# A change to a kernel

A Trainium2 kernel in raw Bass. Each change is traced through the code before it is run; then its result is given, and at the end why.

## The inputs

From the reference program:

~~~python
D_MODEL = 1024
BATCH = 1
SEQ = 256
DEPTH = 1
D_MIX = D_MODEL
HG_WIDTH = D_MIX // 2
HG_DK = 128
HG_DV = 128
HG_HEADS = HG_WIDTH // HG_DV
HG_CHUNK = 64
NSA_WIDTH = D_MIX - HG_WIDTH
NSA_DH = 64
NSA_HEADS = NSA_WIDTH // NSA_DH
NSA_KV_HEADS = 2
NSA_GROUP = NSA_HEADS // NSA_KV_HEADS
CMP_LEN = 32
CMP_STRIDE = 16
SLC_LEN = 64
SLC_TOPK = 16
WIN = 512
Q_BLOCK = 128
PLE_DIM = 256
PEER_HEADS = 8
PEER_NKEYS = 128
PEER_N = PEER_NKEYS * PEER_NKEYS
PEER_DKEY = 256
PEER_TOPK = 16
PEER_TOKEN_BLOCK = 128
EPS = 1e-6
KV_WIDTH = NSA_KV_HEADS * NSA_DH
SPLIT_SIZES = (HG_WIDTH, HG_WIDTH, HG_WIDTH, HG_WIDTH, NSA_WIDTH,
               KV_WIDTH, KV_WIDTH, KV_WIDTH, KV_WIDTH, KV_WIDTH, KV_WIDTH, 3 * NSA_HEADS)
SPLIT_POINTS = tuple(int(v) for v in np.cumsum(SPLIT_SIZES)[:-1])
D_IN = int(sum(SPLIT_SIZES))
DEPTH_2 = 2
SB_HEADS = 8
SB_HEAD_DIM = 64
SB_WIDTH = SB_HEADS * SB_HEAD_DIM
RET_HEADS = 4
RET_HEAD_DIM = 128
RET_WIDTH = RET_HEADS * RET_HEAD_DIM
def setup_inputs(seed=0):
    out = dict(first_inputs(seed))
    for name, value in second_inputs(seed + 1).items():
        if name != "x":
            out[name + "_2"] = value
    return out
def setup_inputs(seed=0):
    import zlib
    import numpy as np
    out = dict(_drawn_inputs(seed))
    spreads = {}
    factors = {'hg_lb_logits': 4.315,
     'hg_out_norm': 3.004,
     'nsa_q_norm': 2.741,
     'nsa_k_norm': 2.976,
     'ple_gate_norm': 8.0,
     'sb_q_gain_2': 8.0,
     'sb_k_gain_2': 8.0,
     'ret_out_gain_2': 7.243,
     'gla_b_alpha_2': 3.708,
     'gla_out_gain_2': 7.808,
     'ffn_norm_g_2': 3.412,
     'ffn_conv_b_2': 8.0}
    for name, (base, spread) in spreads.items():
        noise = np.random.default_rng([zlib.crc32(name.encode()), seed]).standard_normal(out[name].shape)
        drawn = base * np.exp(spread * noise) if base else spread * noise
        out[name] = __import__('jax').numpy.asarray(drawn.astype(out[name].dtype))
    for name, factor in factors.items():
        out[name] = (out[name] * factor).astype(out[name].dtype)
    return out
~~~

## The kernel

This version passes the check below. Parts that the changes do not touch are left out, as marked.

~~~python
from contextlib import ExitStack
import numpy as np
import concourse.bass as bass
from concourse import mybir
F32 = mybir.dt.float32
U32 = mybir.dt.uint32
F32R = mybir.dt.float32r
I32 = mybir.dt.int32
ALU = mybir.AluOpType
ACT = mybir.ActivationFunctionType
X = mybir.AxisListType.X
P = 128
T, D = 256, 1024
TT, KD = T // P, D // P
EPS = 1e-6
# ... lines 16 to 22 stand in the diff
CMP_LEN, CMP_STRIDE = 32, 16
NCMP = (T - CMP_LEN) // CMP_STRIDE + 1
PH, NK, TOPK = 8, 128, 16
PAIRS = PH * TOPK
# ... lines 27 to 44 left out
FCH = FT // 2
FHALF = 2048
FUNITS = 3 * FCH
HQ, HF, HI, HGT, NQ, NKC, NVC, NKS, NVS, NKW, NVW, NGATE, D_IN1 = (
    0, 512, 1024, 1536, 2048, 2560, 2688, 2816, 2944, 3072, 3200, 3328, 3352)
RING = 3
G_MIX, G_LB, FIRST_ROWS = 0, 8, 16
G_OUT1, G_PLE, G_MIX2, G_FFN2, G_OUT2, G_OUT3 = 16, 24, (32, 40), (48, 56), 64, 72
# ... lines 53 to 55 left out
C_COLS = {}
# ... lines 57 to 65 left out
def shape_constants():
    c = np.zeros((P, C_WIDTH), np.float32)
    def put(name, a):
        lo, hi = C_COLS[name]
# ... lines 70 to 105 left out
CHUNK_AT = {}
# ... lines 107 to 109 left out
def bank_plan():
    used, plan, turn = [0, 0], [], 0
    for name, c in CHUNKS:
        if name.startswith("down") or name in ("w_out", "peer_wq"):
            plan.append((OWN, tuple(used)))
        elif name == "ple_proj":
# ... lines 116 to 119 left out
            used[turn] += 1
            turn = 1 - turn
    return plan
PLAN = bank_plan()
# ... lines 124 to 134 stand in the diff
                home[len(units)] = places[name][at]
                units.append((CHUNK_AT[name] + n, half))
                at += 1
# ... lines 138 to 143 stand in the diff
ROOTS = ["mix1", "nsa_qk", "hg", "kc", "nsa_o0", "peer0", "nsa_o1", "peer1", "ple", "mix2a", "sbqk", "ret", "ffn2a", "mix2b", "gla", "ffn2b"]
TURNS = ["mix1", "ple", "mix2a", "out2", "ffn2a", "mix2b", "out3", "ffn2b"]
TILE_TURNS = [("out1", 0), ("peer", 0), ("out1", 1), ("peer", 1)]
TILE_BANK = {("out1", 0): 2, ("peer", 0): 2, ("out1", 1): 0, ("peer", 1): 2}
TURN_GAIN = {"mix1": G_MIX, "out1": G_OUT1, "peer": None, "ple": G_PLE, "mix2a": G_MIX2[0], "out2": G_OUT2,
             "ffn2a": G_FFN2[0], "mix2b": G_MIX2[1], "out3": G_OUT3, "ffn2b": G_FFN2[1]}
BY_CHUNK = {"mix2a": None, "ffn2a": "even_w_out", "ffn2b": "odd_w_out"}
NORMS = ["mix1", "peer0", "peer1", "ple", "mix2a", "ffn2a", "mix2b", "ffn2b"]
N_ROW_DMAS = 24
def two_blocks(nc, a, consts, out):
    with ExitStack() as ctx:
        def sb(name, shape, dt=F32):
            return ctx.enter_context(nc.sbuf_tensor(name, shape, dt))
        def sem(name):
            return ctx.enter_context(nc.semaphore(name))
        h = sb("h", [P, TT, D])
        with ExitStack() as rounded:
            m_lo, m_hi = (rounded.enter_context(nc.sbuf_tensor(n_, [P, KD, T], F32R)) for n_ in ("m_lo", "m_hi"))
# ... lines 162 to 172 stand in the diff
                ("mixed", [P, TT, D]),
                ("proj", [P, 7168]),
                ("arena", [P, 8, 1024]),
                ("k2tok", [P, TT, HH * DK]),
                ("state", [P, 3, HH * GLA_DV]),
                ("wX", [P, 4096])))
        w_hi = [sb(f"w_hi{j}", [P, FHALF], F32R) for j in range(2)]
        w_lo = [sb(f"w_lo{j}", [P, FHALF], F32R) for j in range(2)]
# ... lines 181 to 185 left out
            lo_ring = rounded.enter_context(nc.sbuf_tensor("lo_ring", [P, RING, 4096], F32R))
# ... lines 187 to 191 left out
        gcol = sb("gcol", [P, 96])
# ... lines 193 to 215 left out
        ps = ctx.enter_context(nc.psum_tensor("ps", [P, 8, 512], F32))
        psf = ps[:].rearrange("p b n -> p (b n)")
# ... lines 218 to 222 left out
        def grid(ap, b, c):
            return ap.rearrange("p (b c) -> p b c", b=b, c=c)
        def tokens(lo, n, tt=None):
# ... lines 226 to 230 left out
        vblock = state[0:NH * NCMP, 0, 512:1024].rearrange("p (h d) -> p h d", h=NH)
        pc = state[:, 1, 512:512 + TT * NH * NCMP].rearrange("p (t n) -> p t n", t=TT)
        pcT = state[0:NH * NCMP, 2, 512:512 + TT * P].rearrange("p (t n) -> p t n", t=TT)
        p_raw, pT = grid(proj[:, 6144:6656], TT, T), grid(proj[:, 6656:7168], 2, T)
        rows = mixed[:].rearrange("p a n -> p (a n)")
        g_rows, cw_rows, pe_rows = rows[:, 0:P], grid(rows[:, P:3 * P], 2, P), grid(rows[:, 3 * P:5 * P], 2, P)
        first_rows = rows[0:FIRST_ROWS, 5 * P:6 * P]
        w1 = wX[:].rearrange("p (k l m) -> p k l m", k=2, l=CMP_LEN)
        keys_raw, keysT = grid(wX[:, 0:2048], 16, P), grid(wX[:, 2048:4096], 16, P)
        ple = grid(wX[:, 0:2048], TT, D)
        xT_rows = xT[:].rearrange("p (t a) n -> p t (a n)", t=TT)
        v_slots = [mixed[:, 0, :], mixed[:, 1, :], xT_rows[:, 0, :], xT_rows[:, 1, :],
# ... lines 243 to 249 stand in the diff
            "gain_in", "ident_in", "consts_in", "first_in", "rows_blank", "rows_in", "w1_in", "small_in", "keys_in", "p_in"))
        x_in = [sem(f"x_in{tt}") for tt in range(TT)]
        chunk_loaded = [sem(f"chunk_loaded{i}") for i in range(RING)]
        chunk_done = sem("chunk_done")
        pair_read = [sem("pair_read0"), sem("pair_read1")]
        cols_turned, cols_ready = sem("cols_turned"), sem("cols_ready")
        h_ready, ss_ready, var_ready, std_ready = map(sem, ("h_ready", "ss_ready", "var_ready", "std_ready"))
        tile_src, tile_turned, xT_low, xT_high = map(sem, ("tile_src", "tile_turned", "xT_low", "xT_high"))
        wo_done, res_added, q_done, q_read = map(sem, ("wo_done", "res_added", "q_done", "q_read"))
        src_ready, src1_ready, turn_done, xT_dve, xT_act, rstd_ready = map(sem, (
            "src_ready", "src1_ready", "turn_done", "xT_dve", "xT_act", "rstd_ready"))
        dve_chain, act_chain = map(sem, ("dve_chain", "act_chain"))
        lb_in, lb_exp = sem("lb_in"), sem("lb_exp")
        sig_ready = sem("sig_ready")
        cl_forget, cl_log, cl_diff, cl_exp, cl_ready = map(sem, ("cl_forget", "cl_log", "cl_diff", "cl_exp", "cl_ready"))
        cl_a_done, cl_a_ready, cl_k2_turned, cl_k2_ready = map(sem, (
            "cl_a_done", "cl_a_ready", "cl_k2_turned", "cl_k2_ready"))
        cl_add_done, cl_state_ready, cl_o_done, cl_o_read = map(sem, (
            "cl_add_done", "cl_state_ready", "cl_o_done", "cl_o_read"))
        qk_ready, qk_turned, qk_read = map(sem, ("qk_ready", "qk_turned", "qk_read"))
        blk_ready, hid_done, hid_ready, kvc_done, kvc_ready = map(sem, (
            "blk_ready", "hid_done", "hid_ready", "kvc_done", "kvc_ready"))
        kcd_ready, kc_turned, kcT_ready, vb_done, vb_ready = map(sem, (
            "kcd_ready", "kc_turned", "kcT_ready", "vb_done", "vb_ready"))
        cs_done, cs_shift, cs_exp, pc_ready, pc_turned, pcT_ready, oc_done = map(sem, (
            "cs_done", "cs_shift", "cs_exp", "pc_ready", "pc_turned", "pcT_ready", "oc_done"))
        s_done, s_shift, s_exp, p_turned, pT_ready, pv_done, o_read = map(sem, (
            "s_done", "s_shift", "s_exp", "p_turned", "pT_ready", "pv_done", "o_read"))
        keys_turned, keysT_ready, sk_done, sk_read, ple_turned, pleT_ready = map(sem, (
            "keys_turned", "keysT_ready", "sk_done", "sk_read", "ple_turned", "pleT_ready"))
        best_exp, idx_ready, dots_done, gelu_done, weights_ready = map(sem, (
            "best_exp", "idx_ready", "dots_done", "gelu_done", "weights_ready"))
        u_landed, v_landed = ([sem(f"{side}_landed{i}") for i in range(GATHER_SLOTS)] for side in "uv")
        u_used, v_pe_used, v_dve_used, diag_ready, token_ready = map(sem, (
            "u_used", "v_pe_used", "v_dve_used", "diag_ready", "token_ready"))
        sb_z, sb_l, sb_sp, sb_suf, sb_t, sb_w, sb_wm, sb_o, ret_s, ret_d, ret_o = map(sem, (
# ... lines 286 to 292 stand in the diff
        weights = {}
        for name in ("w_in", "w_out", "peer_wq", "ple_gate_w", "even_w_in", "even_w_out", "odd_w_in", "odd_w_out"):
            src = a[name if name in a else name + "_2"]
            weights[name] = src[0].rearrange("(k p) n -> p k n", p=P)
# ... lines 297 to 299 left out
        def unit_scores(u):
            return proj[:, 2048 + 512 * u:2048 + 512 * (u + 1)]
        def token_tile(tt):
            return psf[:, 512 * TOKEN_BANK[tt]:512 * TOKEN_BANK[tt] + D]
# ... lines 304 to 307 left out
        def product_slot(i):
            name, c = CHUNKS[i]
            n = chunk_width(name, c)
            return slot(i)[:, 0:KD * n].rearrange("p (k n) -> p k n", k=KD)
        def mix_weights(j):
            i, half = MIX_UNITS[j]
            name, c = CHUNKS[i]
            n = chunk_width(name, c)
            if MIX_HOME[j][0] == "key":
                place_ = (slice(0, KD), slice(0, n))
            elif by_features_chunk(i):
                place_ = (slice(0, KD), slice(half * n // 2, (half + 1) * n // 2))
            else:
                place_ = (slice(half * KD // 2, (half + 1) * KD // 2), slice(0, n))
            w, lo = (t[:, i % RING, 0:KD * n].rearrange("p (k n) -> p k n", k=KD)[:, place_[0], place_[1]] for t in (ring, lo_ring))
            kind, at = MIX_HOME[j]
            if kind == "proj":
# ... lines 325 to 331 stand in the diff
        def by_features_chunk(i):
            return CHUNK_AT["odd_w_in"] <= i < CHUNK_AT["odd_w_in"] + 3
        def mix_free(j):
            i, half = MIX_UNITS[j]
            if half == 0 and MIX_HOME[j][0] != "key":
                return mix_done, sum(1 for i_, half_ in MIX_UNITS[:j + 1] if half_ == 0 and MIX_HOME[MIX_AT[i_, 0]][0] != "key")
            return chunk_done, i + 1
        def unit_weights(j):
            layer, k = j // FUNITS, j % FUNITS
            if k < 2 * FCH:
                i, lo = CHUNK_AT[f"up{layer}"] + k // 2, FHALF * (k % 2)
# ... lines 343 to 362 left out
        def _(sp):
            for tt in range(TT):
                sp.dma_start(h[:, tt, :], a["x"][0, tt * P:(tt + 1) * P, :]).then_inc(x_in[tt], 16)
            for i, (name, c) in enumerate(CHUNKS):
                if i >= RING:
                    sp.wait_ge(chunk_done, i - RING + 1)
                if name == "ple_proj":
                    dst, src = slot(i)[:, 0:2048].rearrange("p (k n) -> p k n", k=2), a["ple_proj"][0].rearrange("(k p) n -> p k n", p=P)
                    sp.dma_start(dst, src).then_inc(chunk_loaded[i % RING], 16)
                elif name.startswith("up"):
                    dst = slot(i).rearrange("p (u k n) -> p u k n", u=2, k=KD)
                    sp.dma_start(dst, weights[name][:, :, :, 256 * c:256 * c + 256].rearrange("p k u n -> p u k n")).then_inc(chunk_loaded[i % RING], 16)
                elif name.startswith("down"):
                    dst = slot(i)[:, 0:2048].rearrange("p (k n) -> p k n", k=2)
                    sp.dma_start(dst, weights[name][:, 2 * c:2 * c + 2, :]).then_inc(chunk_loaded[i % RING], 16)
                else:
                    n = chunk_width(name, c)
                    sp.dma_start(product_slot(i), weights[name][:, :, 512 * c:512 * c + n]).then_inc(chunk_loaded[i % RING], 16)
# ... lines 381 to 384 left out
        def _(pe):
            mm = nc.tensor.matmul
            def turn(name):
# ... lines 388 to 390 left out
                if name in NORMS:
                    pe.wait_ge(src1_ready, [m for m in NORMS if not m.startswith("peer")].index(name) + 1)
                for b in range(4):
# ... lines 394 to 397 left out
                    last.then_inc(turn_done, 1)
# ... lines 399 to 408 left out
            def tile_ready(name, tt, k):
                if k % 4 == 0:
                    pe.wait_ge((xT_low, xT_high)[k // 4], TILE_TURNS.index((name, tt)) + 1)
# ... lines 412 to 419 left out
            def begin(i):
                turn_, used = PLAN[i]
                pe.wait_ge(chunk_loaded[i % RING], 16 * (i // RING + 1))
# ... lines 423 to 425 left out
            def by_tokens(i, lo, n, col0):
                w = product_slot(i)
                for tt in range(TT):
                    o = psf[:, 1024 * PLAN[i][0] + 512 * tt + col0:][:, 0:n]
# ... lines 430 to 433 left out
            def by_features(i, tiles, m=P):
                w = product_slot(i)
                for j in range(tiles):
                    o = psf[0:m, 1024 * PLAN[i][0] + T * j:][:, 0:T]
                    for k in range(KD):
# ... lines 439 to 445 stand in the diff
                pe.wait_ge(mix_lo, j + 1)
                features, key = by_features_chunk(i), MIX_HOME[j][0] == "key"
                for tile in range(1 if key else 2):
                    for step, (w, x_) in enumerate(((hi, m_hi), (lo, m_hi), (hi, m_lo))):
                        if step not in steps:
                            continue
                        if i == MIX_FIRST[turn_name] and step == 2:
                            pe.wait_ge(m_lo_ready, MIX_TURNS.index(turn_name) + 1)
                        for k in range(lo.shape[1]):
                            if features:
                                x_ready(k)
                                m = min(P, w.shape[2])
                                o = psf[0:m, 1024 * PLAN[i][0] + T * (2 * half + tile):][:, 0:T]
                                last = mm(o, w[:, k, tile * P:tile * P + m], x_[:, k, :], start=(step == k == 0), stop=(step == 2 and k == KD - 1))
                            else:
                                k_ = half * KD // 2 + k
                                x_ready(k_)
# ... lines 463 to 469 stand in the diff
                if i in MIX_FIRST.values() and not by_features_chunk(i):
                    for steps in ((0, 1), (2,)):
                        for half in range(2):
                            split_unit(i, half, steps, steps == (2,))
                else:
                    for half in range(2 if (i, 1) in MIX_AT else 1):
                        split_unit(i, half, (0, 1, 2), True)
            def chunk_products(n, q1, k1, k2):
                pe.wait_ge(cl_ready, n + 1)
                for hd in range(HH):
                    for tt in range(TT):
                        for cc in range(2):
                            at = slice(tt * P + cc * CH, tt * P + cc * CH + CH)
# ... lines 483 to 515 left out
            def head_turns(n, src, count, bank0):
                for j in range(count):
# ... lines 518 to 520 left out
                    if j % 2:
                        last.then_inc(qk_turned, 1)
# ... lines 523 to 528 left out
            for c in range(7):
# ... lines 530 to 541 left out
                last.then_inc(chunk_done, 1)
# ... lines 543 to 553 left out
            for side in (0, 1):
                pe.wait_ge(pair_read[side], PLAN[i0 + 7][1][side])
# ... lines 556 to 589 left out
            pe.wait_ge(qk_read, 4)
            qT, kT = grid(block(2), 4, T), block(6).rearrange("p (a g t) -> p a g t", a=2, g=NG)
            def half(hd):
# ... lines 593 to 646 left out
            def tile_out(tt, steps=()):
                i1 = CHUNK_AT["w_out"]
                at = slice(tt * P, (tt + 1) * P)
                for c in range(2):
                    begin(i1 + c)
                    for k in range(KD):
# ... lines 653 to 655 left out
                        if k == KD - 1:
                            last.then_inc(chunk_done if tt else wo_done, 1)
                        if (c, k) in steps:
                            attention_step(steps[c, k])
            def tile_query(c, tt, bank):
# ... lines 661 to 668 left out
                last.then_inc(chunk_done if tt else q_done, 1)
            def both_queries(c, bank):
# ... lines 671 to 676 left out
                last.then_inc(chunk_done, 1)
# ... lines 678 to 730 left out
            last.then_inc(chunk_done, 1)
# ... lines 732 to 748 left out
            for c in range(2):
                split_product(CHUNK_AT["ple_gate_w"] + c)
            filler(4, 6)
            turn("mix2a")
            i1 = CHUNK_AT["even_w_in"]
# ... lines 754 to 760 stand in the diff
            def sticks(u):
                at = slice(DH * (u % 2), DH * (u % 2) + DH)
                mm(ps[:, 4 + u % 2, 0:T], skT[at, u // 2, 0:P], sqT[at, u // 2, :], start=True, stop=True)
                mm(ps[:, 4 + u % 2, T:T + P], skT[at, u // 2, P:T], sqT[at, u // 2, P:T], start=True, stop=True).then_inc(sb_z, 1)
# ... lines 765 to 784 left out
            def head_step(i):
                if i >= 2:
                    stuck(i - 2)
                if i < NH:
                    suffixes(i)
                if i + 2 < NH:
                    sticks(i + 2)
            free = 1 - PLAN[i1 + 6][0]
            def rope_turns(kind):
                pe.wait_ge(qk_ready, 3 + kind)
                if kind == 0:
                    pe.wait_ge(pair_read[free], PLAN[i1 + 7][1][free])
                else:
                    pe.wait_ge(qk_read, 9)
                for j in range(HH):
                    for tt in range(TT):
# ... lines 801 to 825 stand in the diff
                    if i < 2:
                        pe.wait_ge(qk_read, 10)
                    else:
                        pe.wait_ge(ret_d, i - 1)
                    o = psf[:, 1024 * free + 512 * (i % 2):][:, 0:T + P]
                    mm(o[:, 0:T], rT[:, 4 + i, 0:P], rT[:, i, :], start=True, stop=True)
                    mm(o[:, T:T + P], rT[:, 4 + i, P:T], rT[:, i, P:T], start=True, stop=True).then_inc(ret_s, 1)
                if i >= 1:
# ... lines 834 to 836 left out
                    v_ = [tokens(2560 + u * DK, DK, tt) for tt in range(TT)]
                    mm(ps[:, 4, u * DK:(u + 1) * DK], d_[:, 0:P], v_[0], start=True, stop=True)
                    mm(ps[:, 5, u * DK:(u + 1) * DK], d_[:, P:T], v_[0], start=True, stop=False)
                    mm(ps[:, 5, u * DK:(u + 1) * DK], d_[:, T:T + P], v_[1], start=False, stop=True).then_inc(ret_o, 1)
# ... lines 841 to 847 left out
            def conv_ffn(layer):
# ... lines 849 to 851 left out
                for c in range(FCH):
                    begin(i1 + c)
                    for u in range(2):
                        j = FUNITS * layer + 2 * c + u
                        hi, lo = (w[:].rearrange("p (k n) -> p k n", k=KD) for w in unit_split(j))
# ... lines 857 to 864 left out
                        last.then_inc(unit_done if u == 0 else chunk_done, 1)
                i1 = CHUNK_AT[f"down{layer}"]
                for c in range(FCH):
                    begin(i1 + c)
                    pe.wait_ge(hidden_ready, layer * FCH + c + 1)
                    hi, lo = (w[:].rearrange("p (k n) -> p k n", k=2) for w in unit_split(FUNITS * layer + 2 * FCH + c))
# ... lines 871 to 876 left out
                    last.then_inc(chunk_done, 1)
# ... lines 878 to 883 left out
            adds, outs = [[4, 7], [5, 6], [4, 7]], [[4, 5], [6, 7]]
# ... lines 885 to 913 left out
        def _(act):
# ... lines 915 to 936 left out
            def scaled(name):
                k = ROOTS.index(name)
                act.wait_ge(rstd_ready, k + 1)
                do(hn[:, 1, :], h[:, 1, :], ACT.Copy, scale=rstd[:, k, 1:2]).then_inc(src1_ready, 1)
# ... lines 941 to 944 left out
            def turn(name):
                n, g = TURNS.index(name), TURN_GAIN[name]
                for b in (1, 3):
                    act.wait_ge(turn_done, 4 * n + b + 1)
                    for k in (2 * b, 2 * b + 1):
                        col = G_ONE if g is None else g + k
                        last = do(turned_to(name)[:, k, :], ps[:, 4 + b, (k % 2) * T:(k % 2 + 1) * T], ACT.Copy,
                                  scale=gcol[:, col:col + 1])
                    last.then_inc(xT_act, 1)
            def mix_cast(j, *first):
                i, home = MIX_UNITS[j][0], MIX_HOME[j]
                act.wait_ge(chunk_loaded[i % RING], 16 * (i // RING + 1))
                before = [j_ for j_ in range(j) if MIX_HOME[j_] == home]
                if before:
                    act.wait_ge(*mix_free(before[-1]))
                for wait in first:
                    act.wait_ge(*wait)
                w, _, hi = mix_weights(j)
                if MIX_HOME[j][0] == "proj":
                    w = w.rearrange("p (t k) n -> p t k n", t=TT)
                do(hi, w, ACT.Copy).then_inc(mix_hi, 1)
            def chunk(i):
                act.wait_ge(chunk_done, i + 1)
                return pair(PLAN[i][0]).rearrange("p (t n) -> p t n", t=TT)
            def copy_tokens(i, col, n=512):
                src = chunk(i)
                do(tokens(col, n), src[:, :, 0:n], ACT.Copy).then_inc(pair_read[PLAN[i][0]], 1)
# ... lines 972 to 983 left out
            def keys_to_tokens(n):
                for tt in range(TT):
                    act.wait_ge(cl_k2_turned, 2 * n + tt + 1)
                    do(k2tok[:, tt, :], ps[:, 5 + tt, :], ACT.Copy).then_inc(cl_k2_ready, 1)
            lo, hi = C_COLS["ident"]
            act.dma_start(cst[:, lo:hi], consts[:, lo:hi]).then_inc(ident_in, 16)
            act.dma_start(first_rows[G_MIX:G_MIX + KD, :], a["mix_norm"][0].rearrange("(r c) -> r c", c=P)).then_inc(first_in, 16)
            act.dma_start(first_rows[G_LB:G_LB + 2 * HH, :], a["hg_lb_logits"].rearrange("l (r c) -> (l r) c", c=P)).then_inc(first_in, 16)
            act.dma_start(cst[:, hi:C_WIDTH], consts[:, hi:C_WIDTH]).then_inc(consts_in, 16)
# ... lines 993 to 999 left out
            act.wait_ge(chunk_done, i0 + 1)
            do(block(0), pair(PLAN[i0][0]), ACT.Sigmoid).then_inc(sig_ready, 1)
            act.wait_ge(chunk_done, i0 + 2)
            do(block(1), pair(PLAN[i0 + 1][0]), ACT.Sigmoid).then_inc(sig_ready, 1)
# ... lines 1004 to 1013 left out
            do(tokens(NKS, T), src[:, 1, :].rearrange("p (t n) -> p t n", t=TT), ACT.Copy).then_inc(pair_read[PLAN[i0 + 5][0]], 1)
            src = chunk(i0 + 6)
            do(gates[:], src[:, :, T:T + 24], ACT.Sigmoid)
            do(tokens(NKW, T), src[:, :, 0:T], ACT.Copy).then_inc(pair_read[PLAN[i0 + 6][0]], 1)
# ... lines 1018 to 1020 left out
            for b, g in enumerate((G_NQ, G_NQ, G_KS, G_KW)):
                act.wait_ge(qk_turned, b + 1)
                dst = block(2)[:, 512 * b:512 * b + 512] if b < 2 else block(6)[:, 512 * (b - 2):512 * (b - 1)]
                do(dst, ps[:, 4 + b, :], ACT.Copy, scale=gcol[:, g:g + 1]).then_inc(qk_read, 1)
# ... lines 1025 to 1039 left out
            def tile_square(tt, c):
                act.wait_ge(res_added, 2 * tt + c + 1)
                at = slice(512 * c, 512 * c + 512)
# ... lines 1043 to 1045 left out
            def tile_turn(name, tt, halves):
                n, bank, g = TILE_TURNS.index((name, tt)), TILE_BANK[name, tt], TURN_GAIN[name]
                for half_ in halves:
                    act.wait_ge(tile_turned, 2 * n + half_ + 1)
                    for k in range(4 * half_, 4 * half_ + 4):
                        col = G_ONE if g is None else g + k
                        last = do(xT[:, k, tt * P:(tt + 1) * P], ps[:, bank + half_, k % 4 * P:(k % 4 + 1) * P], ACT.Copy,
                                  scale=gcol[:, col:col + 1])
                    last.then_inc((xT_low, xT_high)[half_], 1)
            def weights_copied(u):
                nk = (u // NH + 1) * P
                act.wait_ge(p_turned, u + 1)
                do(block(3)[:, (u % 2) * 512:][:, 0:512].rearrange("p (a n) -> p a n", a=2)[:, :, 0:nk],
                   ps[:, 6 + u % 2, :].rearrange("p (a n) -> p a n", a=2)[:, :, 0:nk], ACT.Copy).then_inc(pT_ready, 1)
            def query(c, src, tiles=slice(0, TT)):
                if tiles == slice(0, 1):
                    act.wait_ge(q_done, c + 1)
                else:
                    act.wait_ge(chunk_done, CHUNK_AT["peer_wq"] + c + 1)
                dst = proj[:, (c % 2) * 1024:(c % 2 + 1) * 1024].rearrange("p (j t n) -> p j t n", j=2 * HPAIR, t=TT)[:, :, tiles, :]
                do(dst, src.rearrange("p (j t n) -> p j t n", j=2 * HPAIR, n=P), ACT.Copy).then_inc(q_read, 1)
            def scores_out(u):
                place_ = SK_ORDER.index(u)
                act.wait_ge(sk_done, place_ + 1)
                do(unit_scores(u), ps[:, 4 + place_ % SCORE_BANKS, :], ACT.Copy).then_inc(sk_read, 1)
            def token_copied(tt):
                act.wait_ge(tile_src, TILE_TURNS.index(("peer", tt)) + 1)
                if tt == 0:
                    act.wait_ge(keysT_ready, 1)
                else:
                    act.wait_ge(pair_read[1], PLAN[CHUNK_AT["ple_proj"] + 1][1][1])
                do(token_tile(tt), hn[:, tt, :], ACT.Copy).then_inc(token_ready, 1)
# ... lines 1078 to 1093 left out
            do(wX[:, 2048:4096], psf[:, 2048:4096], ACT.Copy).then_inc(keysT_ready, 1)
# ... lines 1095 to 1114 left out
            do(pT.rearrange("p k t -> p (k t)"), ps[:, 0, :], ACT.Copy).then_inc(pleT_ready, 1)
            act.wait_ge(chunk_done, CHUNK_AT["ple_proj"] + 1)
            for side in (0, 1):
                do(ple[:, side, :], pair(side), ACT.Copy).then_inc(pair_read[side], 1)
# ... lines 1119 to 1129 left out
            for u in range(UNITS):
                for b in range(UROWS):
# ... lines 1132 to 1139 left out
                    if v_on_pe(u, b):
# ... lines 1141 to 1144 left out
                        do(diags[n % DIAGS], ident, ACT.Copy, scale=gatew[:, u * UROWS + b:u * UROWS + b + 1]).then_inc(diag_ready, 1)
# ... lines 1146 to 1150 left out
            even = MIX_AT[CHUNK_AT["even_w_in"], 0]
            mix_cast(even)
            mix_cast(even + 1)
            for c in range(2):
                act.wait_ge(chunk_done, i1 + c + 1)
                do(proj[:, c * 1024:(c + 1) * 1024], pair(PLAN[i1 + c][0]), ACT.Sigmoid).then_inc(pair_read[PLAN[i1 + c][0]], 1)
                if c == 0:
                    mix_cast(even + 2)
                    mix_cast(even + 3)
            squares("mix2a")
            root("mix2a", TT)
            scaled("mix2a")
# ... lines 1163 to 1176 stand in the diff
                act.wait_ge(qk_turned, 4 + b + 1)
                do(block(b // 2)[:, 512 * (b % 2):512 * (b % 2) + 512], ps[:, 4 + b, :], ACT.Copy,
                   scale=gcol[:, g:g + 1]).then_inc(qk_read, 1)
            W = T + P
            free = 1 - PLAN[i1 + 6][0]
            outs = MIX_AT[CHUNK_AT["even_w_out"], 0]
            chain = 0
            for i in range(NH + 1):
                if i < NH:
# ... lines 1186 to 1192 left out
                    do(e, e, ACT.Exp, scale=-1.0).then_inc(act_chain, 1)
# ... lines 1194 to 1198 left out
                    act.wait_ge(sb_t, u + 1)
                    if u >= 2:
                        act.wait_ge(sb_o, u - 1)
                    do(block(6 + u % 2)[:, W:2 * W], block(4 + u % 2)[:, W:2 * W], ACT.Exp).then_inc(sb_w, 1)
# ... lines 1203 to 1216 stand in the diff
            do(block(5)[:, 0:512], ps[:, 4, :], ACT.Square).then_inc(ret_sq, 1)
            act.wait_ge(ret_gated, 1)
            do(block(5)[:, 512:1024], ps[:, 5, :], ACT.Square).then_inc(ret_sq, 1)
            root("ret", TT * HH)
            turn("out2")
            def conv_ffn(layer):
                name, j = "ffn2" + "ab"[layer], FUNITS * layer
                act.wait_ge(chunk_done, CHUNK_AT[("even_w_out", "odd_w_out")[layer]] + 1)
# ... lines 1225 to 1230 left out
                for c in range(FCH):
# ... lines 1232 to 1237 left out
                    do(g_hi[:, 2 * c:2 * c + 2, :], e, ACT.Copy).then_inc(g_hi_ready, 1)
                for k in range(2 * FCH + 2, FUNITS):
                    cast(j + k)
            def cast(j):
                i, w = unit_weights(j)
                act.wait_ge(chunk_loaded[i % RING], 16 * (i // RING + 1))
# ... lines 1244 to 1246 left out
                do(w_hi[j % 2][:], w, ACT.Copy).then_inc(hi_ready, 1)
# ... lines 1248 to 1258 left out
            act.wait_ge(chunk_done, i1 + 1)
            do(gaT[:], pair(PLAN[i1][0])[0:16, 0:T], ACT.Copy).then_inc(pair_read[PLAN[i1][0]], 1)
            mix_cast(odd + 4)
            act.wait_ge(chunk_done, i1 + 2)
            do(block(0), pair(PLAN[i1 + 1][0]), ACT.Copy, scale=DK ** -0.5).then_inc(pair_read[PLAN[i1 + 1][0]], 1)
# ... lines 1264 to 1269 left out
            do(block(5), block(5), ACT.Exp, scale=-1.0).then_inc(act_chain, 1)
# ... lines 1271 to 1274 left out
            act.wait_ge(chunk_done, i1 + 3)
            do(block(2), pair(PLAN[i1 + 2][0]), ACT.Copy).then_inc(pair_read[PLAN[i1 + 2][0]], 1)
# ... lines 1277 to 1288 left out
            do(tokens(2048, 512), src, ACT.Silu).then_inc(pair_read[PLAN[i1 + 5][0]], 1)
            outs = MIX_AT[CHUNK_AT["odd_w_out"], 0]
# ... lines 1291 to 1297 left out
            do(tokens(2560, 512), src, ACT.Silu).then_inc(pair_read[PLAN[i1 + 6][0]], 1)
# ... lines 1299 to 1304 left out
        def _(dve):
            v = nc.vector
            links = [0]
            def link(ins):
                links[0] += 1
                ins.then_inc(dve_chain, 1)
                dve.wait_ge(dve_chain, links[0])
# ... lines 1312 to 1343 left out
            def tile_residual(tt):
                for c in range(2):
                    if tt == 0:
                        dve.wait_ge(wo_done, c + 1)
                    else:
                        dve.wait_ge(chunk_done, CHUNK_AT["w_out"] + c + 1)
# ... lines 1350 to 1359 left out
            def turn(name):
                n, g = TURNS.index(name), TURN_GAIN[name]
                for b in (0, 2):
                    dve.wait_ge(turn_done, 4 * n + b + 1)
# ... lines 1364 to 1368 left out
            def residual(name, first_unit=None):
                i1 = CHUNK_AT[name]
                for c in range(2):
                    if c and first_unit is not None:
                        split(first_unit)
                        split(first_unit + 1)
                    dve.wait_ge(chunk_done, i1 + c + 1)
                    o = h[:, :, 512 * c:512 * (c + 1)]
                    v.tensor_tensor(o, o, pair(PLAN[i1 + c][0]).rearrange("p (t n) -> p t n", t=TT), ALU.add)\
                        .then_inc(pair_read[PLAN[i1 + c][0]], 1)
            def split(j):
                w = unit_weights(j)[1]
                dve.wait_ge(hi_ready, j + 1)
# ... lines 1382 to 1390 stand in the diff
                dve.wait_ge(xT_dve, 2 * (n + 1))
                dve.wait_ge(xT_act, 2 * (n + 1))
                for k in range(KD):
                    ins = v.scalar_tensor_tensor(m_lo[:, k, :], ps[:, 4 + k // 2, (k % 2) * T:(k % 2 + 1) * T], gcol[:, g + k:g + k + 1],
                                                 m_hi[:, k, :].bitcast(F32), ALU.mult, ALU.subtract)
                ins.then_inc(m_lo_ready, 1)
# ... lines 1397 to 1449 left out
            v.tensor_copy(gcol[:, 0:FIRST_ROWS], ps[:, 0, 0:FIRST_ROWS]).then_inc(cols_ready, 1)
# ... lines 1451 to 1464 left out
            v.scalar_tensor_tensor(block(0), pair(PLAN[i0][0]), DK ** -0.5, block(0), ALU.mult, ALU.mult).then_inc(pair_read[PLAN[i0][0]], 1)
            dve.wait_ge(sig_ready, 2)
            for hd in range(HH):
                f = grid(block(1), HH, T)[:, hd, :]
                ins = v.tensor_scalar(f, f, lbw[:, 5, hd:hd + 1], lbw[:, 0, hd:hd + 1], ALU.mult, ALU.add)
                if hd == 0:
                    ins.then_inc(pair_read[PLAN[i0 + 1][0]], 1)
# ... lines 1472 to 1478 left out
            v.tensor_tensor(gate, src, gate, ALU.mult).then_inc(pair_read[PLAN[i0 + 3][0]], 1)
# ... lines 1480 to 1644 left out
            def best_keys(u, hd):
                dve.wait_ge(sk_read, SK_ORDER.index(u) + 1)
# ... lines 1647 to 1701 left out
            def expert_sum(tt):
# ... lines 1703 to 1706 left out
                v.tensor_tensor(h[:, tt, :], h[:, tt, :], psf[:, 2048 + D * tt:2048 + D * (tt + 1)], ALU.add).then_inc(h_ready, 1)
# ... lines 1708 to 1781 left out
            for j in (0, 1):
                mix_split(even + j)
            for c in range(2):
                if c:
                    for j in (2, 3):
                        mix_split(even + j)
                dve.wait_ge(*read_out(i1 + c))
                g_ = grid(proj[:, c * 1024:(c + 1) * 1024], TT, 512)
                link(v.tensor_tensor(g_, g_, ple[:, :, 512 * c:512 * (c + 1)], ALU.mult))
                v.tensor_tensor(h[:, :, 512 * c:512 * (c + 1)], h[:, :, 512 * c:512 * (c + 1)], g_, ALU.add).then_inc(h_ready, 1)
            norm("mix2a")
            turn("mix2a")
            mix_low("mix2a")
# ... lines 1795 to 1800 stand in the diff
            for tt in range(TT):
                ins = v.tensor_tensor(block(4 + tt), tokens(0, 1024, tt), tokens(0, 1024, tt), ALU.mult)
            link(ins)
            link(v.tensor_reduce(std[:, k, 0:32], grid(block(4, 2), 32, DH), X, ALU.add))
# ... lines 1805 to 1809 left out
            def rope(tt, kind):
                dve.wait_ge(*read_out(i1 + 3 + kind))
                shape = (P, HH, 64)
                at = slice(HH * kind * P, HH * (kind + 1) * P)
                x_, o, t_ = (x.rearrange("p (h e d) -> p h e d", h=HH, e=2) for x in (
                    tokens(1536 + 512 * kind, 512, tt), rot[:, tt, at], rot_sin[:, tt, at]))
# ... lines 1816 to 1818 left out
                v.tensor_tensor(o[:, :, 0, :], x_[:, :, 0, :], cos, ALU.mult)
                link(v.tensor_tensor(o[:, :, 1, :], x_[:, :, 1, :], cos, ALU.mult))
                v.tensor_tensor(o[:, :, 0, :], o[:, :, 0, :], t_[:, :, 0, :], ALU.subtract)
# ... lines 1822 to 1827 stand in the diff
            def diagonal(ap):
                return grid(ap, 3, P)[:, 0:3:2, :]
            strict = cview("sbmask").unsqueeze(1).broadcast_to((P, 2, P))
            for i in range(NH + 3):
# ... lines 1832 to 1850 left out
                if i in (3, 4, 6, 7):
                    rope(i % 2 if i > 4 else i - 3, i // 5)
                if i >= 3:
# ... lines 1854 to 1862 stand in the diff
                    dve.wait_ge(ret_o, i - 1)
                dc = grid(cview("decay"), HH, T)[:, i, :]
                s_ = psf[:, 1024 * free + 512 * (i % 2):][:, 0:W]
# ... lines 1866 to 1873 left out
            k = ROOTS.index("ret")
            link(v.tensor_reduce(std[:, k, 0:TT * HH], grid(block(5), TT * HH, DK), X, ALU.add))
            r = rsqrt("ret", std[:, k, 0:TT * HH], TT * HH, width=DK)
            v.tensor_tensor(mixed[:, :, 512:1024].rearrange("p t (h d) -> p t h d", h=HH), block(4).rearrange("p (t h d) -> p t h d", t=TT, h=HH),
# ... lines 1878 to 1884 stand in the diff
                two = slice(2 * c, 2 * c + 2)
                dve.wait_ge(g_hi_ready, layer * FCH + c + 1)
                v.tensor_tensor(g_lo[:, two, :], conv[:, c % 2], g_hi[:, two, :].bitcast(F32), ALU.subtract).then_inc(hidden_ready, 1)
            def conv_ffn(layer):
# ... lines 1889 to 1891 left out
                n, g = TURNS.index(name), TURN_GAIN[name]
                dve.wait_ge(xT_dve, 2 * (n + 1))
                dve.wait_ge(xT_act, 2 * (n + 1))
                for k in range(KD):
                    ins = v.scalar_tensor_tensor(x_lo[:, k, :], ps[:, 4 + k // 2, (k % 2) * T:(k % 2 + 1) * T], gcol[:, g + k:g + k + 1],
# ... lines 1897 to 1899 left out
                for c in range(FCH):
# ... lines 1901 to 1917 left out
                    dve.wait_ge(chunk_done, i1 + c + 1)
                    split(j + 2 * c + 3)
                    dve.wait_ge(conv_silu, layer * FCH + c + 1)
                    v.tensor_tensor(e, e, v_, ALU.mult).then_inc(pair_read[PLAN[i1 + c][0]], 1)
# ... lines 1922 to 1926 left out
                dve.wait_ge(chunk_done, CHUNK_AT[f"down{layer}"] + FCH)
                for tt in range(TT):
                    v.tensor_tensor(h[:, tt, :], h[:, tt, :], psf[:, 2048 + D * tt:2048 + D * (tt + 1)], ALU.add).then_inc(down_read, 1)
# ... lines 1930 to 1953 left out
            outs = MIX_AT[CHUNK_AT["odd_w_out"], 0]
# ... lines 1955 to 1964 left out
            for half_ in range(2):
                dve.wait_ge(*read_out(i1 + 5 + half_))
                at = slice(512 * half_, 512 * half_ + 512)
# ... lines 1968 to 1977 left out
        def _(pool):
# ... lines 1979 to 2014 left out
            pool.wait_ge(tile_src, TILE_TURNS.index(("out1", 1)) + 1)
# ... lines 2016 to 2061 left out
~~~

## The check

Each version is built for the chip and then run in the instruction-level simulator with its race detector on. The run must end, and the outputs must be finite and agree with the reference within bounds. A version can fail by a data race, a semaphore race, a deadlock, NaN or inf, wrong values, a read of memory that it has not written, or a refusal by the build. The simulator fills memory that was never written with NaN and refuses most reads of bytes that still belong to an earlier tile. The race detector takes semaphore waits and drains, with what follows from them, as order. Queue order serves between TensorE's matmuls and transposes, except in the row-tile case below; on another engine it does not order a compute instruction's write after an earlier compute instruction's read, whatever the distance. It also counts as data races, when nothing orders them, two engines on one PSUM bank and 32-partition quadrant, reads included; two matmuls from different row tiles of one tiling mode into one bank and quadrant; and two Pool instructions in which different Q7 cores both read or both write the same 16 partitions, the cores being counted from each operand's start partition. A wait on an engine's compute instruction covers its earlier compute instructions. Most reads of SBUF or PSUM bytes last written under another tensor's name are refused, padding included.

## Change 1, to the kernel above

~~~diff
--- before.py
+++ after.py
@@ -16,7 +16,7 @@
 BIG = 1e30
 CH = 64
 NCH = T // CH
-STICK_EVERY = 6
+STICK_EVERY = 18
 HH, DK = 4, 128
 HG_DV, GLA_DV = 128, 256
 NH, NG, DH = 8, 2, 64
@@ -124,11 +124,12 @@
 def split_plan():
     units, home = [], {}
     places = {"ple_gate_w": (("arena", 0), ("arena", 2), ("arena", 4), ("arena", 6)),
-              "even_w_in": (("wX", 1), ("mixed", 0), ("arena", 2), ("arena", 0), ("wX", 1), ("mixed", 0)),
-              "even_w_out": (("wX", 1), ("proj", 0), ("arena", 6), ("wX", 0)),
+              "even_w_in": (("wX", 1), ("mixed", 0), ("arena", 2), ("arena", 0), ("wX", 1), ("mixed", 0)) +
+              (("state", 0), ("arena", 2), ("wX", 1), ("proj", 0)) * 2,
+              "even_w_out": (("state", 0), ("wX", 1), ("arena", 6), ("wX", 0)),
               "odd_w_in": (("key", 0), ("up_x", 0), ("up_x", 1)) + (("wX", 0), ("wX", 1), ("mixed", 0)) * 3 + (("wX", 0),),
               "odd_w_out": (("wX", 1), ("wX", 0), ("arena", 0), ("arena", 2))}
-    for name, chunks in (("ple_gate_w", 2), ("even_w_in", 3), ("even_w_out", 2), ("odd_w_in", 7), ("odd_w_out", 2)):
+    for name, chunks in (("ple_gate_w", 2), ("even_w_in", 7), ("even_w_out", 2), ("odd_w_in", 7), ("odd_w_out", 2)):
         at = 0
         for n in range(chunks):
             for half in range(1 if name == "odd_w_in" and n == 0 else 2):
@@ -138,6 +139,8 @@
     return units, home
 MIX_UNITS, MIX_HOME = split_plan()
 MIX_AT = {unit: j for j, unit in enumerate(MIX_UNITS)}
+STICK_UNITS = [MIX_AT[CHUNK_AT["even_w_in"] + c, half] for c in range(3, 7) for half in range(2)]
+CAST_ON_VECTOR = STICK_UNITS[1::2]
 MIX_FIRST = {"ple": CHUNK_AT["ple_gate_w"], "mix2a": CHUNK_AT["even_w_in"], "out2": CHUNK_AT["even_w_out"],
              "mix2b": CHUNK_AT["odd_w_in"], "out3": CHUNK_AT["odd_w_out"]}
 MIX_TURNS = list(MIX_FIRST)
@@ -162,11 +165,11 @@
         hn = sb("hn", [P, TT, D])
         xT = sb("xT", [P, KD, T])
         with ExitStack() as rounded:
-            hi_mixed, hi_proj, hi_arena, _, hi_wX = (rounded.enter_context(nc.sbuf_tensor(*t)) for t in (
+            hi_mixed, hi_proj, hi_arena, hi_state, hi_wX = (rounded.enter_context(nc.sbuf_tensor(*t)) for t in (
                 ("hi_mixed", [P, FHALF], F32R),
                 ("hi_proj", [P, 7168], F32R),
                 ("hi_arena", [P, 8, 1024], F32R),
-                ("beside_state", [P, TT * HH * DK + 3 * HH * GLA_DV], F32),
+                ("hi_state", [P, 2, FHALF], F32R),
                 ("hi_wX", [P, 2, FHALF], F32R)))
         with ExitStack() as outside_ffn:
             mixed, proj, arena, k2tok, state, wX = (outside_ffn.enter_context(nc.sbuf_tensor(*t, F32)) for t in (
@@ -243,7 +246,6 @@
                    wX[:, 2048:3072], wX[:, 3072:4096], proj[:, 0:1024], proj[:, 1024:2048]]
         rot, rot_sin = (wX[:, 0:2048].rearrange("p (t n) -> p t n", t=TT),
                         state[:].rearrange("p c n -> p (c n)")[:, 1024:3072].rearrange("p (t n) -> p t n", t=TT))
-        raw = [grid(t, 4, T)[:, k, :] for t in (k2tok[:].rearrange("p t n -> p (t n)"), state[:, 0, :]) for k in range(4)]
         squared = state[:, 0:2, :]
         diags = [state[:, 2, P * j:P * (j + 1)] for j in range(DIAGS)]
         gain_in, ident_in, consts_in, first_in, rows_blank, rows_in, w1_in, small_in, keys_in, p_in = map(sem, (
@@ -286,7 +288,7 @@
             "sb_z", "sb_l", "sb_sp", "sb_suf", "sb_t", "sb_w", "sb_wm", "sb_o", "ret_s", "ret_d", "ret_o"))
         conv_ready, conv_silu, hidden_ready, x_lo_ready = map(sem, ("conv_ready", "conv_silu", "hidden_ready", "x_lo_ready"))
         hi_ready, lo_ready, g_hi_ready, unit_done, down_read = map(sem, ("hi_ready", "lo_ready", "g_hi_ready", "unit_done", "down_read"))
-        mix_hi, mix_lo, mix_done, m_lo_ready, raw_ready = map(sem, ("mix_hi", "mix_lo", "mix_done", "m_lo_ready", "raw_ready"))
+        mix_hi, mix_lo, mix_done, m_lo_ready = map(sem, ("mix_hi", "mix_lo", "mix_done", "m_lo_ready"))
         sb_read, ret_sq, ret_gated = map(sem, ("sb_read", "ret_sq", "ret_gated"))
         gla_sq = sem("gla_sq")
         ple_sig, alpha_done, alpha_read, out_stored = map(sem, ("ple_sig", "alpha_done", "alpha_read", "out_stored"))
@@ -325,7 +327,7 @@
                 return w, lo, hi_proj[:].rearrange("p (t n) -> p t n", t=TT)[:, :, 0:1024].rearrange("p t (k n) -> p t k n", k=2)
             hi = {"key": lambda: hi_key[:], "up_x": lambda: (x_hi, x_lo)[at][:].rearrange("p k t -> p (k t)"),
                   "arena": lambda: hi_arena[:, at:at + 2, :].rearrange("p a n -> p (a n)"),
-                  "mixed": lambda: hi_mixed[:], "wX": lambda: hi_wX[:, at, :]}[kind]()
+                  "mixed": lambda: hi_mixed[:], "wX": lambda: hi_wX[:, at, :], "state": lambda: hi_state[:, at, :]}[kind]()
             return w, lo, hi.rearrange("p (k n) -> p k n", n=w.shape[2])
         def row_of(w, k):
             return w[:, k, :] if len(w.shape) == 3 else w[:, k // 2, k % 2, :]
@@ -439,7 +441,7 @@
                         x_ready(k)
                         last = mm(o, w[:, k, j * P:j * P + m], xT[:, k, :], start=(k == 0), stop=(k == KD - 1))
                 return last
-            def split_unit(i, half, steps, last_step):
+            def split_unit(i, half, steps, last_step, behind=None):
                 j = MIX_AT[i, half]
                 _, lo, hi = mix_weights(j)
                 turn_name = [m for m in MIX_TURNS if MIX_FIRST[m] <= i][-1]
@@ -463,7 +465,11 @@
                                 o = psf[:, 1024 * PLAN[i][0] + 512 * tile:][:, 0:512]
                                 last = mm(o, x_[:, k_, tile * P:(tile + 1) * P], row_of(w, k), start=(step == k_ == 0),
                                           stop=(step == 2 and k_ == KD - 1), skip_group_check=True)
-                if last_step:
+                            if behind is not None:
+                                if last_step and (tile, step, k) == (1, 2, KD // 2 - 1):
+                                    last.then_inc(chunk_done if half else mix_done, 1)
+                                behind()
+                if last_step and behind is None:
                     last.then_inc(chunk_done if half or key else mix_done, 1)
             def split_product(i):
                 begin(i)
@@ -754,7 +760,6 @@
             for c in range(3):
                 split_product(i1 + c)
             pe.wait_ge(qk_ready, 2)
-            pe.wait_ge(raw_ready, 1)
             head_turns(1, lambda j, tt: tokens(j * P, P, tt), 8, 4)
             sqT, skT = grid(block(0), 4, T), grid(block(1), 4, T)
             rT = grid(block(2, 2), 8, T)
@@ -801,25 +806,22 @@
                         last = nc.tensor.transpose(psf[:, 1024 * free + j * T + tt * P:][:, 0:P],
                                                    rot[:, tt, (HH * kind + j) * P:(HH * kind + j + 1) * P], ident)
                 last.then_inc(qk_turned, 1)
-            n = 0
+            products_done = [0]
+            def stick_steps():
+                products_done[0] += 1
+                n = products_done[0]
+                if n == STICK_EVERY:
+                    pe.wait_ge(qk_read, 8)
+                    sticks(0)
+                    sticks(1)
+                elif n % STICK_EVERY == 0 and n // STICK_EVERY - 2 < NH + 1:
+                    head_step(n // STICK_EVERY - 2)
+                if n in (3 * 48 + 12, 3 * 48 + 42):
+                    rope_turns(n % 48 // 24)
             for c in range(3, 7):
                 begin(i1 + c)
-                w = product_slot(i1 + c)
-                for tt in range(TT):
-                    o = psf[:, 1024 * PLAN[i1 + c][0] + 512 * tt:][:, 0:512]
-                    for k in range(KD):
-                        last = mm(o, raw[k][:, tt * P:(tt + 1) * P], w[:, k, :], start=(k == 0), stop=(k == KD - 1))
-                        n += 1
-                        if k == KD - 1 and tt == TT - 1:
-                            last.then_inc(chunk_done, 1)
-                        if n == STICK_EVERY:
-                            pe.wait_ge(qk_read, 8)
-                            sticks(0)
-                            sticks(1)
-                        elif n % STICK_EVERY == 0 and n // STICK_EVERY - 2 < NH + 1:
-                            head_step(n // STICK_EVERY - 2)
-                        if c == 6 and n % 16 in (4, 14):
-                            rope_turns(n % 16 // 8)
+                for half in range(2):
+                    split_unit(i1 + c, half, (0, 1, 2), True, stick_steps)
             head_step(NH + 1)
             for i in range(HH + 1):
                 if i < HH:
@@ -1163,14 +1165,11 @@
             turn("mix2a")
             i1 = CHUNK_AT["even_w_in"]
             mix_cast(even + 4)
-            for k in range(KD):
-                if k % 4 == 0:
-                    act.wait_ge(turn_done, 4 * TURNS.index("mix2a") + 4)
-                last = do(raw[k], ps[:, 4 + k // 2, (k % 2) * T:(k % 2 + 1) * T], ACT.Copy, scale=gcol[:, G_MIX2[0] + k:G_MIX2[0] + k + 1])
-            last.then_inc(raw_ready, 1)
             mix_cast(even + 5)
             for c in range(3):
                 copy_tokens(i1 + c, 512 * c)
+                if c == 1:
+                    mix_cast(STICK_UNITS[0])
                 if c == 1:
                     root("sbqk", 32)
             for b, g in enumerate((G_SBQ, G_SBQ, G_SBK, G_SBK)):
@@ -1203,14 +1202,17 @@
                 if i in (2, 5, 7):
                     c = 3 + (2, 5, 7).index(i)
                     copy_tokens(i1 + c, 512 * c)
-                if i in (6, 7):
-                    mix_cast(outs + i - 6, (qk_turned, 8))
+                if i in (0, 3, 5):
+                    mix_cast(STICK_UNITS[(2, 4, 6)[(0, 3, 5).index(i)]])
+                if i == 7:
+                    mix_cast(outs)
                 if i == NH:
                     for kind in range(2):
                         act.wait_ge(qk_turned, 8 + kind + 1)
                         do(block(2 + kind), pair(free), ACT.Copy).then_inc(qk_read, 1)
             src = chunk(i1 + 6)
             do(tokens(3072, 512), src, ACT.Silu).then_inc(pair_read[PLAN[i1 + 6][0]], 1)
+            mix_cast(outs + 1)
             mix_cast(outs + 2, (sb_o, NH))
             mix_cast(outs + 3, (qk_turned, 10))
             act.wait_ge(ret_o, HH)
@@ -1382,9 +1384,16 @@
                 v.tensor_tensor(w_lo[j % 2][:], w, w_hi[j % 2][:].bitcast(F32), ALU.subtract).then_inc(lo_ready, 1)
             def mix_split(j):
                 w, lo, hi = mix_weights(j)
-                dve.wait_ge(mix_hi, j + 1)
                 if MIX_HOME[j][0] == "proj":
                     w, lo = (x.rearrange("p (t k) n -> p t k n", t=TT) for x in (w, lo))
+                if j in CAST_ON_VECTOR:
+                    i = MIX_UNITS[j][0]
+                    dve.wait_ge(chunk_loaded[i % RING], 16 * (i // RING + 1))
+                    dve.wait_ge(*mix_free([j_ for j_ in range(j) if MIX_HOME[j_] == MIX_HOME[j]][-1]) if MIX_HOME[j] in [MIX_HOME[j_] for j_ in range(j)]
+                                else (qk_turned, 8))
+                    link(v.tensor_copy(hi, w))
+                else:
+                    dve.wait_ge(mix_hi, sum(j_ not in CAST_ON_VECTOR for j_ in range(j + 1)))
                 v.tensor_tensor(lo, w, hi.bitcast(F32), ALU.subtract).then_inc(mix_lo, 1)
             def mix_low(name):
                 n, g = TURNS.index(name), TURN_GAIN[name]
@@ -1795,6 +1804,7 @@
             for j in (4, 5):
                 mix_split(even + j)
             i1 = CHUNK_AT["even_w_in"]
+            mix_split(STICK_UNITS[1])
             dve.wait_ge(*read_out(i1))
             dve.wait_ge(*read_out(i1 + 1))
             k = ROOTS.index("sbqk")
@@ -1822,6 +1832,7 @@
                 ins = v.tensor_tensor(o[:, :, 1, :], o[:, :, 1, :], t_[:, :, 1, :], ALU.add)
                 if tt == TT - 1:
                     ins.then_inc(qk_ready, 1)
+            mix_split(STICK_UNITS[0])
             free, gate = 1 - PLAN[i1 + 6][0], tokens(3072, 512)
             outs = MIX_AT[CHUNK_AT["even_w_out"], 0]
             W = T + P
@@ -1854,9 +1865,10 @@
                     u = i - 3
                     dve.wait_ge(sb_o, u + 1)
                     v.tensor_copy(mixed[:, :, u * DH:(u + 1) * DH], grid(ps[:, 6 + u % 2, W:512], TT, DH)).then_inc(sb_read, 1)
-                if i >= NH:
-                    if i < NH + 2:
-                        mix_split(outs + i - NH)
+                if i in (1, 2, 3, 4, 5, 7):
+                    mix_split(STICK_UNITS[2 + (1, 2, 3, 4, 5, 7).index(i)])
+                if i == NH + 1:
+                    mix_split(outs)
             for i in range(HH):
                 dve.wait_ge(ret_s, i + 1)
                 if i >= 2:
@@ -1878,7 +1890,7 @@
                             grid(r, TT, HH).unsqueeze(3).broadcast_to((P, TT, HH, DK)), ALU.mult).then_inc(src_ready, 1)
             turn("out2")
             mix_low("out2")
-            for j in (2, 3):
+            for j in (1, 2, 3):
                 mix_split(outs + j)
             residual("even_w_out", 0)
             def hidden_low(layer, c):
~~~

### Trace

1. Hunks in order.
 - `STICK_EVERY` goes from 6 to 18.
 - `split_plan` gives `even_w_in` 7 chunks, with homes for the 8 new units; `even_w_out` homes now start at ("state", 0).
 - `STICK_UNITS` and `CAST_ON_VECTOR` are new.
 - `beside_state` (F32) becomes `hi_state` [P, 2, 2048] F32R.
 - `raw` and `raw_ready` go; `mix_weights` learns "state".
 - `split_unit` gains `behind`, called after each product.
 - PE: the wait on `raw_ready` goes, and chunks 3..6 run through `split_unit`.
 - ACT: the raw copies go; casts of `STICK_UNITS[0]`, [2], [4], [6] come in, and the `outs` casts move.
 - DVE: `mix_split` casts odd stick units itself; its calls are placed anew.

2. Unit numbers. `ple_gate_w` holds units 0..3, `even_w_in` 4..17, `even_w_out` 18..21. So `STICK_UNITS` is 10..17 and `CAST_ON_VECTOR` is 11, 13, 15, 17. Homes: 10 state 0, 11 arena 2, 12 wX 1, 13 proj 0, 14 state 0, 15 arena 2, 16 wX 1, 17 proj 0; 18 state 0, 19 wX 1, 20 arena 6, 21 wX 0.

3. Space and overlay. `hi_state` takes 2·2048·4 = 16384 bytes. `beside_state` took (2·512 + 3·1024)·4 = 16384 bytes. No growth. Half 0 covers `k2tok` and `state[:, 0]`, the bytes the old `raw` used; half 1 is `state` columns 1024:3072, where `rot_sin` lies. The stick units use only half 0, so `rot_sin` is untouched.

4. Is the `mix_hi` count still right? ACT casts 4..9, then 10 at c == 1, 12, 14, 16 at i = 0, 3, 5, then 18 at i == 7, then 19, 20, 21. That is ascending. `dve.wait_ge(mix_hi, sum(j_ not in CAST_ON_VECTOR ...))` gives 11 for unit 10, 12 for unit 12, 13 for unit 14, 14 for unit 16 and 15 for unit 18. Each equals the ordinal of its own cast, which settles the count.

5. The vector cast's home waits. Unit 11 (arena 2): last earlier user is 6, half 0, so `mix_free(6)` is `mix_done` >= 4 (units 0, 2, 4, 6). Unit 13 (proj 0) has no earlier user and takes `(qk_turned, 8)`, after the turns that read those token columns. Unit 15 follows 11, `chunk_done` i1+4; unit 17 follows 13, `chunk_done` i1+5. `link(v.tensor_copy(hi, w))` makes DVE wait for its own copy before the subtract reads it, as the Trainium skill asks of a same-engine read-after-write.

6. Does the interleave hang? Each unit has 2·3·4 = 24 products, each chunk 48, total 192. Sticks come at n = 18, `head_step(0)` at 36, `head_step(1)` at 54, `head_step(8)` at 180. Unit 12 starts after n = 48 and needs DVE's pass i = 1; unit 16 starts after 144 and needs i = 5, whose printed wait `sb_o` >= 3 is met by `stuck(2)` in `head_step(4)` at n = 108. Unit 17 starts after 168 and needs i = 7, whose `sb_o` >= 5 comes from `head_step(6)` at 144. Rope turns at 156 and 186 need `qk_ready` 3 and 4, given by passes 4 and 7. No cycle shows in the printed waits; the bodies of the DVE and ACT passes are partly left out.

7. `mix_done` and `chunk_done` with `behind`: the increment fires at `(tile, step, k) == (1, 2, KD // 2 - 1)`, i.e. k = 3, the last product of the unit, since `lo.shape[1]` is 4. It comes before `behind()`, on the right instruction. One increment per unit, as before.

8. Now `mix_lo`. PE gates a unit by count alone: `pe.wait_ge(mix_lo, j + 1)`. This is sound only if DVE splits units in ascending j. The DVE calls read: `mix_split(even + j)` for 4, 5 (units 8, 9), then `mix_split(STICK_UNITS[1])`, unit 11, then the sbqk sums and scaling, then after `rope` is defined `mix_split(STICK_UNITS[0])`, unit 10. After unit 9 `mix_lo` is 10; unit 11 raises it to 11; unit 10 raises it to 12.

9. PE's first stick unit is chunk i1+3, half 0, j = 10, waiting for `mix_lo` >= 11. Unit 11's split meets it. Unit 10's own subtract, which writes `lo` (rows k 0..3 of `lo_ring` slot (i1+3) % 3), need not have begun. PE's step 0 reads `hi` and step 1 reads `lo` of unit 10, so the operands of unit 10 are gated by another unit's completion.

10. Does some other wait order PE after unit 10's split? Before the loop PE waits `qk_ready` 2 and runs `head_turns(1, ...)`. `qk_ready` 3 and 4 come from `rope`, called only in the i loop, so the second increment belongs to the q/k scaling, whose lines are left out; its place follows the `sbqk` reduce, ahead of `mix_split(STICK_UNITS[0])`. `begin(i1 + 3)` waits `chunk_loaded` and a bank's `pair_read`, incremented by ACT's copies. None follows the subtract of unit 10. `sticks` with `qk_read` 8 comes only at n = 18, after the first `lo` reads at n = 5..8, and is ACT's increment.

11. Could the earlier unit's `mix_hi` cover the `hi` side? ACT's cast of unit 10 precedes `copy_tokens` of c == 2, and PE may see that only through a `pair_read`; the `lo` side does not depend on it. For `lo`, DVE writes bytes that PE reads with nothing between. Likely a race first, not an unwritten read.

12. The later units. Unit 11 waits for 12, reached after unit 10's split, which follows 11's on DVE. Units 12..17 are split in order at i = 1, 2, 3, 4, 5, 7, then 18 at i == NH + 1, then 19, 20, 21 under `for j in (1, 2, 3)`. Only the pair 10/11 is swapped.

13. Weighing. Space, homes, cast counts and the interleave close on the printed lines. The swapped splits leave unit 10's `lo` write by DVE unordered with PE's read in the first stick product set. The order of the two calls is fixed in the code, so the detector should meet it once both accesses have run, unless the simulator refuses PE's read first. Wrong values could follow too, but the unordered access is the earlier finding. The forecast is a data race on `lo_ring`.

Verdict before the run: it fails with a data race (chance of passing: 6 in 100).

### Result

The version failed with a data race.

~~~text
RaceCondition: Single-core race (core 0)
READ(lo_ring) without proper synchronization with prior op WRITE(lo_ring) which is DVE instruction #895, but this READ is only synchronized with DVE instructions through #894.
Prior Instruction I-9913 : DVE TensorTensor wait:S[mix_hi]>=11 out=[dt.float32r@lo_ring_set+4096:[[12288, 128], [1, 2048]]] in=[dt.float32@ring_set+4096:[[12288, 128], [1, 2048]], dt.float32@hi_state_set:[[4096, 128], [1, 2048]]] op=AluOpType.subtract  update:S[mix_lo]++1
Current Instruction I-2555 :  PE Matmult out=[dt.float32@ps_set:[[4096, 128], [1, 512]]] in=[dt.float32r@lo_ring_set+4096:[[12288, 128], [1, 512]], dt.float32r@m_hi_set:[[2048, 128], [1, 128]]] start_tensor_calc=False stop_tensor_calc=False tile_size=(128, 128) tile_position=(0, 0) 
  Fil
~~~

## Trying a fix

Steps 8 to 10 found it: the matmul I-2555 reads unit 10's half of `lo_ring`, which subtract I-9913, DVE #895, writes behind `mix_hi` >= 11; order reaches only #894. The repair tried here splits unit 10 before 11; moving unit 11 down leaves the `sbqk` work otherwise unchanged.

~~~diff
--- before.py
+++ after.py
@@ -1805,5 +1805,4 @@
                 mix_split(even + j)
             i1 = CHUNK_AT["even_w_in"]
-            mix_split(STICK_UNITS[1])
             dve.wait_ge(*read_out(i1))
             dve.wait_ge(*read_out(i1 + 1))
@@ -1834,4 +1833,5 @@
                     ins.then_inc(qk_ready, 1)
             mix_split(STICK_UNITS[0])
+            mix_split(STICK_UNITS[1])
             free, gate = 1 - PLAN[i1 + 6][0], tokens(3072, 512)
             outs = MIX_AT[CHUNK_AT["even_w_out"], 0]
~~~

Every printed split is now in ascending order, so `mix_lo` >= 11 includes unit 10's subtract and >= 12 unit 11's. Unit 11 still waits for its chunk and for `mix_done` >= 4, both reached before PE needs it after n = 24, so no cycle appears. No space or count changes. The remaining risk is a second race that the first one hid, in the new homes or the vector casts, where left-out lines touch the same bytes. Chance of passing: 80 in 100.

The patched version passed the check.

The run confirms that splitting unit 10 before unit 11 passes the check; the patched version was not run on a chip. The patch cures the fault: the two `mix_lo` counts again stand for their own units, with no new wait. It gives up only the place of unit 11's vector cast and split ahead of the `sbqk` sums. The other printed `mix_split` calls already ascend, so no further place needs mending.

## Why change 1 failed

PE gates each unit by count alone, `pe.wait_ge(mix_lo, j + 1)`, so a count names a unit only if DVE splits in ascending order. The rule comes from the code's counting. Before the change the printed splits ascended, and chunks 3..6 had none: they read `raw` behind `raw_ready`.

A chip is exposed too: the Trainium skill's architecture page calls unsynchronised access by parallel engines a real hazard. PE could read unit 10's half of `lo_ring` before the subtract has written it; this was not run on a chip.

The trace in hindsight. Step 8 decided it, by listing DVE's calls in order against the count that PE waits for; steps 9 and 10 carried it to the `lo_ring` slot. Step 11's "only through a `pair_read`" is too narrow: ACT runs `root("sbqk", 32)` after the cast of unit 10, so PE's wait on `qk_ready` 2 likely covers the `hi` side, though the lines between are left out.

Recounted: the `mix_hi` ordinals 11, 12, 13, 14 and 15, the 192 products, `head_step(8)` at 180 and the 16384 bytes of `hi_state` all hold.

Step 10 rested partly on left-out lines for the second `qk_ready` increment, and the result settles that doubt: nothing ordered the read after the subtract. Step 6 left part of the DVE and ACT passes unseen; the patched version keeps that interleave and runs to the end in the simulator.

To carry over. When a consumer waits on a shared count that stands for "unit j is ready", list the producer's calls in program order after any unit is moved or given to another engine; unless some other wait orders that reader, one swapped pair lets a later unit's increment release an earlier unit's reader.
